# A change to a kernel

A Trainium2 kernel in Tile. Each change is traced through the code before it is run; then its result is given, and at the end why.

## The inputs

From the reference program:

~~~python
D_MODEL = 2048
BATCH = 1
SEQ = 256
DEPTH = 1
CHUNK = 64
SB_HEADS = 8
SB_HEAD_DIM = 128
SB_WIDTH = SB_HEADS * SB_HEAD_DIM
Q_BLOCK = 128
SGU_GROUPS = 8
SGU_GROUP_DIM = 128
SGU_WIDTH = SGU_GROUPS * SGU_GROUP_DIM
SGU_BLOCK = 128
N_BRANCHES = 2
IN_COLS = 3 * SB_WIDTH + 2 * SGU_WIDTH + N_BRANCHES * D_MODEL
N_GROUPS = 4
EXPERTS_PER_GROUP = 8
N_EXPERTS = N_GROUPS * EXPERTS_PER_GROUP
TOP_K_INNER = 2
D_EXPERT = 512
EXPERT_BLOCK = 128
LN_EPS = 1e-5
DEEPNORM_ALPHA = (2.0 * DEPTH) ** 0.25
DEEPNORM_BETA = (8.0 * DEPTH) ** -0.25
kernel_name = "chunk_causal_hybrid_sb_sgu_hmoe_deepnorm"
_drawn_inputs = setup_inputs
def setup_inputs(seed: int = 0) -> dict:
    key = jax.random.key(seed)
    ks = jax.random.split(key, 24)
    f32 = jnp.float32
    d = D_MODEL
    def nrm(k, shape, scale):
        return jax.random.normal(k, shape, f32) * scale
    return {
        "x": nrm(ks[0], (BATCH, SEQ, d), 1.0),
        "c": nrm(ks[1], (BATCH, d), 1.0),
        "w_ada": nrm(ks[2], (DEPTH, d, 6 * d), d ** -0.5),
        "b_ada": nrm(ks[3], (DEPTH, 6 * d), 0.01),
        "w_in": nrm(ks[4], (DEPTH, d, IN_COLS), d ** -0.5),
        "sgu_w": nrm(ks[5], (DEPTH, SGU_GROUPS, SGU_BLOCK, SGU_BLOCK), 0.5 * SGU_BLOCK ** -0.5),
        "sgu_b": 1.0 + nrm(ks[6], (DEPTH, SGU_GROUPS, SGU_BLOCK), 0.02),
        "sgu_ln_g": 1.0 + nrm(ks[7], (DEPTH, SGU_WIDTH), 0.02),
        "sgu_ln_b": nrm(ks[8], (DEPTH, SGU_WIDTH), 0.02),
        "w_proj_a": nrm(ks[9], (DEPTH, SB_WIDTH, d), SB_WIDTH ** -0.5),
        "w_proj_b": nrm(ks[10], (DEPTH, SGU_WIDTH, d), SGU_WIDTH ** -0.5),
        "w_out": nrm(ks[11], (DEPTH, d, d), DEEPNORM_BETA * d ** -0.5),
        "ln1_g": 1.0 + nrm(ks[12], (DEPTH, d), 0.02),
        "ln1_b": nrm(ks[13], (DEPTH, d), 0.02),
        "w_group": nrm(ks[14], (DEPTH, d, N_GROUPS), d ** -0.5),
        "b_group": nrm(ks[15], (DEPTH, N_GROUPS), 0.01),
        "w_router": nrm(ks[16], (DEPTH, d, N_EXPERTS), d ** -0.5),
        "b_router": nrm(ks[17], (DEPTH, N_EXPERTS), 0.01),
        "w_gate": nrm(ks[18], (DEPTH, N_EXPERTS, d, D_EXPERT), d ** -0.5),
        "w_up": nrm(ks[19], (DEPTH, N_EXPERTS, d, D_EXPERT), d ** -0.5),
        "w_down": nrm(ks[20], (DEPTH, N_EXPERTS, D_EXPERT, d), DEEPNORM_BETA * D_EXPERT ** -0.5),
        "ln2_g": 1.0 + nrm(ks[21], (DEPTH, d), 0.02),
        "ln2_b": nrm(ks[22], (DEPTH, d), 0.02),
    }
def setup_inputs(seed=0):
    import zlib
    import numpy as np
    out = dict(_drawn_inputs(seed))
    spreads = {}
    factors = {'b_ada': 4.654,
     'sgu_b': 8.0,
     'sgu_ln_g': 36.078,
     'sgu_ln_b': 36.112,
     'b_group': 64.0,
     'b_router': 19.984,
     'ln2_g': 7.489,
     'ln2_b': 7.803}
    for name, (base, spread) in spreads.items():
        noise = np.random.default_rng([zlib.crc32(name.encode()), seed]).standard_normal(out[name].shape)
        drawn = base * np.exp(spread * noise) if base else spread * noise
        out[name] = __import__('jax').numpy.asarray(drawn.astype(out[name].dtype))
    for name, factor in factors.items():
        out[name] = (out[name] * factor).astype(out[name].dtype)
    return out
~~~

## The kernel

This version passes the check below. Parts that the changes do not touch are left out, as marked.

~~~python
import math
from contextlib import ExitStack
import concourse.bass as bass
import concourse.tile as tile
from concourse import mybir
from concourse._compat import with_exitstack
F32 = mybir.dt.float32
F32R = mybir.dt.float32r
I32 = mybir.dt.int32
AF = mybir.ActivationFunctionType
ALU = mybir.AluOpType
AX = mybir.AxisListType
D = 2048
KT = 16
NT = 2
T = 256
H = 8
G = 8
NE = 32
EPS = 1e-5
ALPHA = 2.0 ** 0.25
FAR = 1000.0
NST = 4
NW = 6
NM8 = 8
NMORE = 2
ADA3 = (2, 1, 0, 0, 1, 1, 0, 1, 1, 1)
ADAM = (1, 1, 1, 1, 1, 1, 1, 1, 2, 1, 1, 1, 1, 1, 1, 1)
ADAO = (1, 1, 1, 1)
PACE0 = (2, 2, 0, 0, 0, 0, 0, 0, 0, 0)
PACE1 = (1, 1, 1, 0, 1, 1, 1, 2, 1, 0)
PACE2 = (0, 2, 2, 1, 1, 0, 1, 1, 1, 0)
# ... lines 33 to 38 stand in the diff
    nc = tc.nc
    E = mybir.EngineType
    ctx.enter_context(tc.manual_schedule(engines={E.SP, E.Pool}))
    cp = ctx.enter_context(tc.tile_pool(name="consts", bufs=1))
    wk = ctx.enter_context(tc.tile_pool(name="work", bufs=1))
    ps = ctx.enter_context(tc.tile_pool(name="psum", bufs=1, space=bass.MemoryType.PSUM))
    V, S, P, TE = nc.vector, nc.scalar, nc.gpsimd, nc.tensor
    def m8(name, dt=F32):
        return wk.tile([128, D], dt, name=name, tag="m8", bufs=NM8)
    def w8(name, dt=F32):
        return wk.tile([128, D], dt, name=name, tag="w", bufs=NW)
    def k4(name, dt=F32):
        return wk.tile([128, 1024], dt, name=name, tag="k4", bufs=1)
    def k2(name, dt=F32):
        return wk.tile([128, 512], dt, name=name, tag="k2", bufs=4)
    def k1(name, dt=F32):
        return wk.tile([128, 256], dt, name=name, tag="k1", bufs=5)
    def pa(name):
        return ps.tile([128, 512], F32, name=name, tag="pa", bufs=4)
    def pb(name):
        return ps.tile([128, 512], F32, name=name, tag="pb", bufs=4)
    def blocks(t, n=4):
        return [t[:, 512 * i:512 * (i + 1)] for i in range(n)]
    def row_bcast(v):
        return bass.AP(tensor=v.tensor, offset=v.offset, ap=[[0, 128], [1, D]])
    ring = [cp.tile([128, D], F32, name=f"ring{i}") for i in range(NST)]
    at = [0]
    def chunk(src, cond=None):
        t = ring[at[0] % len(ring)]
        at[0] += 1
        dst = t if len(src.shape) == 2 else t.rearrange("p (a b) -> p a b", a=src.shape[1])
        if cond is None:
            nc.sync.dma_start(dst, src)
        else:
            nc.sync.dma_start(dst, src, cond=cond)
        return t
    cact = cp.tile([128, KT], F32, name="cact")
    S.dma_start(cact, c_t)
    bcol = cp.tile([128, 6 * KT], F32, name="bcol")
    S.dma_start(bcol, b_adac)
    brc = cp.tile([36, 1], F32, name="brc")
    S.dma_start(brc, b_r)
    lnc = cp.tile([128, 2, G], F32, name="lnc")
    S.dma_start(lnc, sgu_ln)
    wr = cp.tile([128, KT, 36], F32, name="wr")
    S.dma_start(wr, w_r)
    l1c = cp.tile([128, 3, KT], F32, name="l1c")
    S.dma_start(l1c[:, 0:2], ln1_c)
    ones = cp.tile([128, 128], F32, name="ones")
    V.memset(ones, 1.0)
    V.memset(l1c[:, 2:3], 1.0)
    before = cp.tile([128, 128], F32, name="before")
    P.affine_select(before, ones, [[1, 128]], ALU.is_gt, 0.0, base=0, channel_multiplier=-1)
    notbefore = cp.tile([128, 128], F32, name="notbefore")
    V.tensor_scalar(notbefore, before, -1.0, 1.0, op0=ALU.mult, op1=ALU.add)
    ident = cp.tile([128, 128], F32, name="ident")
    P.affine_select(ident, ones, [[1, 128]], ALU.is_equal, 0.0, base=0, channel_multiplier=-1)
    quart = cp.tile([128, 1], F32, name="quart")
    V.memset(quart, 0.0)
    for r in range(4):
        V.memset(quart[32 * r:32 * r + 1], 1.0)
    eps = cp.tile([128, 1], F32, name="eps")
    V.memset(eps, EPS)
    desc = cp.tile([128, 8], F32, name="desc")
    P.iota(desc, pattern=[[-1, 8]], base=8, channel_multiplier=0, allow_small_or_imprecise_dtypes=True)
    slotc = cp.tile([128, 11], F32, name="slotc")
    V.memset(slotc, -1.0)
    for r in range(4):
        P.iota(slotc[32 * r:32 * r + 32, 0:1], pattern=[[0, 1]], base=0, channel_multiplier=1,
               allow_small_or_imprecise_dtypes=True)
    for h in range(2):
        P.iota(slotc[64 * h:64 * h + 64, 1 + h:9:2], pattern=[[64, 4]], base=32, channel_multiplier=1,
               allow_small_or_imprecise_dtypes=True)
        P.iota(slotc[64 * h:64 * h + 64, 9 + h:10 + h], pattern=[[0, 1]], base=0, channel_multiplier=1,
# ... lines 113 to 120 stand in the diff
    ecol = cp.tile([32, 2], F32, name="ecol")
    P.iota(ecol, pattern=[[0, 2]], base=0, channel_multiplier=1, allow_small_or_imprecise_dtypes=True)
    V.memset(erow[:, 0:1], 1e6)
    V.memset(ecol[0:1, 1:2], 1e6)
    csg = cp.tile([128, KT], F32, name="csg")
    S.activation(csg, cact, AF.Silu)
    V.tensor_scalar(bcol[:, KT:2 * KT], bcol[:, KT:2 * KT], 1.0, None, op0=ALU.add)
    V.tensor_scalar(bcol[:, 4 * KT:5 * KT], bcol[:, 4 * KT:5 * KT], 1.0, None, op0=ALU.add)
    def stats(parts, name):
        st = wk.tile([128, 4, 6], F32, name=f"st_{name}", tag="st", bufs=4)
        for i, p in enumerate(parts):
            V.bn_stats(st[:, i], p)
        return moments(st, len(parts), name)
    def moments(st, n, name):
        mv = wk.tile([128, 4], F32, name=f"mv_{name}", tag="mv", bufs=4)
        V.bn_aggr(mv[:, 0:2], st[:, :n])
# ... lines 137 to 140 left out
    def turn_x():
        X = []
        for n in range(NT):
            t = m8(f"x{n}")
            nc.sync.dma_start(t, x[n * 128:(n + 1) * 128])
            X.append(t)
        for n in range(NT):
            mv = stats(blocks(X[n]), f"x{n}")
            V.tensor_scalar(X[n], X[n], mv[:, 0:1], mv[:, 2:3], op0=ALU.subtract, op1=ALU.mult)
        for kp in range(8):
            pt = pb(f"pt{kp}")
            for k in range(2):
                for n in range(NT):
                    TE.transpose(pt[:, k * 256 + n * 128:k * 256 + (n + 1) * 128],
                                 X[n][:, (2 * kp + k) * 128:(2 * kp + k + 1) * 128], ident)
            S.copy(nT[kp // 4][:, (kp % 4) * 512:(kp % 4 + 1) * 512], pt)
    def split(w):
        wh, wl = w8("wh", F32R), w8("wl", F32R)
        S.copy(wh, w)
        V.tensor_sub(wl, w, wh)
        return wh, wl
    def split_out(dh, dl, src):
        S.copy(dh, src)
        V.tensor_sub(dl, src, dh)
    def mm3(acc, lh, ll, rh, rl, first, last):
        TE.matmul(acc, lh, rh, start=first, stop=False)
        TE.matmul(acc, lh, rl, start=False, stop=False)
        TE.matmul(acc, ll, rh, start=False, stop=last)
    big = wk.tile([128, KT * SLOTS], F32R, name="hT", tag="big", bufs=1)
    hh, hl = big[:, :2 * D], big[:, 2 * D:4 * D]
    def hT(part, kt, c0=0, c1=256):
        return part[:, kt * 256 + c0:kt * 256 + c1]
    w_at = [0]
    def in_chunk():
        i = w_at[0]
        w_at[0] += 1
        return split(chunk(w_in[i]))
    def row_part(accs, parts, kts, w, c0, first, last):
        wh, wl = parts
        for k, kt in enumerate(kts):
            s = slice(k * w + c0, k * w + c0 + 512)
# ... lines 182 to 184 left out
    def col_part(accs, parts, kts, w, c0):
        wh, wl = parts
        for t in range(4):
            for k, kt in enumerate(kts):
                s = slice(k * w + c0 + t * 128, k * w + c0 + (t + 1) * 128)
                mm3(accs[t // 2][:, (t % 2) * 256:(t % 2 + 1) * 256], wh[:, s], wl[:, s], hT(hh, kt), hT(hl, kt),
                    k == 0, kt == kts[-1])
    def col_tile(name, parts=None):
        wh, wl = parts or in_chunk()
        acc = pa(name)[:, :256]
        for kt in range(KT):
            s = slice(kt * 128, (kt + 1) * 128)
            mm3(acc, wh[:, s], wl[:, s], hT(hh, kt), hT(hl, kt), kt == 0, kt == KT - 1)
        return acc
    cols = {n: cp.tile([128, KT], F32, name=n) for n in ("sh1", "sc1", "sh2", "sc2")}
    def ada_part(v, src, k0, wd):
        pg = pb(f"pg{v}")
        comp = k2(f"comp{v}")[:, :wd]
        for i, a in enumerate(src):
            w = chunk(a)
            for k in range(D // wd):
                kt = D // wd * i + k
                col, ws = csg[:, kt:kt + 1], w[:, wd * k:wd * (k + 1)]
# ... lines 208 to 240 left out
    def in_stage(kts):
        w = D // len(kts)
        first, last = kts[0] == 0, kts[-1] == KT - 1
        for kt in kts:
# ... lines 245 to 247 left out
        for dst in (None, sut, qT, kT_, vtv):
            for g in range(2):
                c0 = g * 512 % w
# ... lines 251 to 264 left out
    gate1, gate2 = [None], [None]
# ... lines 266 to 304 left out
    def grow(extra):
        nonlocal ring
        r = at[0] % len(ring)
        ring = ring[r:] + ring[:r] + extra
        at[0] = 0
    def shrink(gone):
        nonlocal ring
        r = at[0] % len(ring)
        ring = [t for t in ring[r:] + ring[:r] if not any(t is g for g in gone)]
        at[0] = 0
# ... lines 315 to 328 left out
    nc.sync.dma_start(bsg, bass.AP(tensor=sgu_b.tensor, offset=sgu_b.offset, ap=[[0, 128], [1, 1024]]))
# ... lines 330 to 393 left out
    def head_sum(b):
        for i in range(2):
            zs, sp = tall[b][i], tall[b][2 + i]
# ... lines 397 to 419 left out
    heads.enter_context(tc.manual_schedule(engines={E.PE, E.Activation, E.DVE}))
# ... lines 421 to 441 left out
    for sg in kept:
# ... lines 443 to 446 left out
    def mT(part, kt, c0=0, c1=256):
# ... lines 448 to 458 left out
        for b, (oh, ol, sg) in enumerate(((oah, oal, sa), (obh, obl, sb))):
# ... lines 460 to 468 left out
    big = wk.tile([128, KT * SLOTS], F32, name="tl", tag="big", bufs=1)
    t_ = [big[:, n * D:(n + 1) * D] for n in range(NT)]
# ... lines 471 to 482 left out
    st1 = [wk.tile([128, 4, 6], F32, name=f"st_t{n}", tag="st", bufs=4) for n in range(NT)]
    def residual(g, n, acc):
        s = slice(g * 512, (g + 1) * 512)
        y = k2("yt")
        V.tensor_mul(y, acc, g1[:, s])
        V.scalar_tensor_tensor(t_[n][:, s], t_[n][:, s], ALPHA, y, op0=ALU.mult, op1=ALU.add)
        V.bn_stats(st1[n][:, g], t_[n][:, s])
    plT = pb("plT")[:36, :256]
    def turn(kp):
        pt = pb(f"ptr{kp}")
        for k in range(2):
            for n in range(NT):
                TE.transpose(pt[:, k * 256 + n * 128:k * 256 + (n + 1) * 128],
                             t_[n][:, (2 * kp + k) * 128:(2 * kp + k + 1) * 128], ident)
        tT = k2("tT")
        S.copy(tT, pt)
        return tT
    def route(kp, tT):
        for k in range(2):
            kt = 2 * kp + k
            TE.matmul(plT, wr[:, kt], tT[:, k * 256:(k + 1) * 256], start=kt == 0, stop=kt == KT - 1)
    c4 = cp.tile([36, 4], F32, name="c4")
    rowc = cp.tile([128, 4, 36], F32, name="rowc")
    def fold_shift():
        pr0 = pb("pr0")
        for kt in range(KT):
            TE.matmul(pr0[:36, 0:1], wr[:, kt], cols["sh2"][:, kt:kt + 1], start=kt == 0, stop=kt == KT - 1)
        V.tensor_add(c4[:, 3:4], pr0[:36, 0:1], brc)
        V.tensor_mul(wr, wr, cols["sc2"][:, :, None].to_broadcast([128, KT, 36]))
    def fold_scale():
        pr1 = pb("pr1")
        for kt in range(KT):
            TE.matmul(pr1[:36, 0:3], wr[:, kt], l1c[:, :, kt], start=kt == 0, stop=kt == KT - 1)
        V.tensor_copy(c4[:, 0:3], pr1[:36, 0:3])
        V.tensor_mul(wr, wr, l1c[:, 1, :, None].to_broadcast([128, KT, 36]))
    def fold_rows():
        prc = pb("prc")
        for i in range(4):
            TE.transpose(prc[:, i * 64:i * 64 + 36], c4[:, i:i + 1].to_broadcast([36, 128]), ident[:36, :36])
        V.tensor_copy(rowc, prc[:, :256].rearrange("p (i e) -> p i e", i=4)[:, :, :36])
    for g in range(4):
        accs = [pa(f"y{g}{n}") for n in range(NT)]
        for q in range(4):
            wh, wl = split(chunk(w_o[g * 4 + q]))
            for n in range(NT):
                for k in range(4):
                    kt = 4 * q + k
                    s = slice(k * 512, (k + 1) * 512)
                    mm3(accs[n], mT(mh, kt, n * 128, n * 128 + 128), mT(ml, kt, n * 128, n * 128 + 128),
                        wh[:, s], wl[:, s], kt == 0, kt == KT - 1)
# ... lines 533 to 542 left out
                route(kp, turn(kp))
    ctx.enter_context(tc.manual_schedule(engines={E.PE, E.Activation, E.DVE}))
    xa = [w8(f"xa{n}") for n in range(NT)]
    nh = [m8(f"nh{n}", F32R) for n in range(NT)]
    nl = [m8(f"nl{n}", F32R) for n in range(NT)]
    nst = at[0] % NST
    ring = ring[nst:] + ring[:nst]
    ring += [w8(f"ringw{i}") for i in range(4)] + [m8(f"ringm{i}") for i in range(4)]
    at[0] = 0
    def sources(e):
        return [w_gu[e, c] for c in range(8)] + [w_down[e, j * 128:(j + 1) * 128] for j in range(4)]
    def load(src, cond=None, new=()):
        t = [chunk(a, None if c in new else cond) for c, a in enumerate(src)]
        return t[:8], t[8:]
    def some(i):
        return nc.sync.value_load(cnt[:1, CS + i:CS + i + 1], min_val=0, max_val=T) > 0
# ... lines 559 to 565 stand in the diff
        c = wk.tile([128, 8], F32, name=f"sc{n}", tag=f"sc{n}")
        V.scalar_tensor_tensor(xa[n], xa[n], mv[:, 2:3], l1b, op0=ALU.mult, op1=ALU.add, accum_out=c[:, 0:1])
        V.tensor_scalar(c[:, 1:2], c[:, 0:1], -1.0 / D, None, op0=ALU.mult)
        V.scalar_tensor_tensor(c[:, 6:7], mv[:, 0:1], -1.0, mv[:, 2:3], op0=ALU.mult, op1=ALU.mult)
        sc[n] = (mv, c)
    def norm_b(n):
        c = sc[n][1]
        S.activation(nh[n], xa[n], AF.Square, bias=c[:, 1:2], accum_out=c[:, 2:3])
        S.activation(c[:, 3:4], c[:, 2:3], AF.Sqrt, bias=eps, scale=1.0 / D)
    def norm_c(n):
        mv, c = sc[n]
        V.reciprocal(c[:, 4:5], c[:, 3:4])
        V.tensor_mul(c[:, 5:6], c[:, 1:2], c[:, 4:5])
    def normed(n, dst):
        c = sc[n][1]
        S.activation(dst, xa[n], AF.Identity, bias=c[:, 5:6], scale=c[:, 4:5])
    def part(n):
        mv, c = sc[n]
        V.scalar_tensor_tensor(tmp[:, n], rowc[:, 1], c[:, 6:7], rowc[:, 0], op0=ALU.mult, op1=ALU.add)
        V.scalar_tensor_tensor(tmp[:, n], rowc[:, 2], c[:, 1:2], tmp[:, n], op0=ALU.mult, op1=ALU.add)
        V.scalar_tensor_tensor(lg[:, n], pl[:, n * 64:n * 64 + 36], mv[:, 2:3], tmp[:, n], op0=ALU.mult, op1=ALU.add)
    def rt(shape, name):
        return wk.tile([128] + shape, F32, name=name, tag=name)
    lg = rt([NT, 36], "lg")
    pp = rt([2, NT, NE], "pp")
    rw = rt([2, NT, NE], "rw")
    tmp = pp.rearrange("p a n e -> p (a n e)")[:, :NT * 36].rearrange("p (n e) -> p n e", n=NT)
# ... lines 593 to 595 left out
    mvs.append(moments(st1[1], 4, "t1"))
# ... lines 597 to 601 left out
    lT = k1("lT")
    S.copy(lT[:36], plT)
    pl = pb("pl")
    for n in range(NT):
        TE.transpose(pl[:, n * 64:n * 64 + 36], lT[:36, n * 128:(n + 1) * 128], ident[:36, :36])
    ioslot = k2("ioslot")
    P.iota(ioslot, pattern=[[1, 512]], base=0, channel_multiplier=0, allow_small_or_imprecise_dtypes=True)
    norm_b(0)
    norm_a(1, mvs[1])
    norm_b(1)
    norm_c(0)
    part(0)
    part(1)
    c = sc[0][1]
    V.tensor_scalar(t_[0], xa[0], c[:, 1:2], c[:, 4:5], op0=ALU.add, op1=ALU.mult)
    norm_c(1)
# ... lines 618 to 625 stand in the diff
    V.memset(eh[:, 2:3], 0.0)
    def first_max(vals, w, name):
        m = rt([NT, 1], name + "m")
        V.tensor_reduce(m, vals, axis=AX.X, op=ALU.max)
        oh = rt([NT, w], name + "o")
        V.tensor_tensor(oh, vals, m.to_broadcast([128, NT, w]), op=ALU.is_equal)
        V.tensor_mul(oh, oh, desc[:, None, :w].to_broadcast([128, NT, w]))
        f = rt([NT, 1], name + "f")
        V.tensor_reduce(f, oh, axis=AX.X, op=ALU.max)
        V.tensor_tensor(oh, oh, f.to_broadcast([128, NT, w]), op=ALU.is_equal)
        return m, oh
    gl = lg[:, :, 0:4]
    gm, go = first_max(gl, 4, "g")
    gob = go[:, :, :, None].to_broadcast([128, NT, 4, 8])
    el = rw[:, 0].rearrange("p n (g e) -> p n g e", g=4)
    V.tensor_mul(el, lg[:, :, 4:36].rearrange("p n (g e) -> p n g e", g=4), gob)
    ig = rt([NT, 8], "ig")
    V.tensor_reduce(ig, el.rearrange("p n g e -> p n e g"), axis=AX.X, op=ALU.add)
    m1, o1 = first_max(ig, 8, "e1")
    ig2 = rt([NT, 8], "ig2")
    V.scalar_tensor_tensor(ig2, o1, -1e30, ig, op0=ALU.mult, op1=ALU.add)
    m2, o2 = first_max(ig2, 8, "e2")
    ee = rt([2, NT, NE], "ee")
    for k, o in ((0, o1), (1, o2)):
        V.tensor_tensor(ee[:, k].rearrange("p n (g e) -> p n g e", g=4), gob,
                        o[:, :, None, :].to_broadcast([128, NT, 4, 8]), op=ALU.mult)
    V.tensor_add(eh[:, 0:2], ee[:, 0], ee[:, 1])
    pcn = pb("pcn")[:NE, :128]
    for n in range(NT):
        TE.matmul(pcn, eh[:, n], ones, start=n == 0, stop=n == NT - 1)
    cntT = k1("cntT")[:NE, :128]
    V.tensor_copy(cntT, pcn)
    pk = pb("pk")
    TE.matmul(pk[:, :96], before, eh.rearrange("p a e -> p (a e)"), start=True, stop=False, skip_group_check=True)
    TE.matmul(pk[:, 32:64], ones, eh[:, 0], start=False, stop=False, skip_group_check=True)
    TE.matmul(pk[:, :96], cntT, before[:NE, None, :NE].to_broadcast([NE, 3, NE]), start=False, stop=True,
              skip_group_check=True)
    for n in range(NT):
        TE.matmul(pk[:, 96:128], ones, eh[:, n], start=n == 0, stop=n == NT - 1, skip_group_check=True)
    ge = rt([NT, 4], "ge")
    V.tensor_tensor(ge, gl, gm.to_broadcast([128, NT, 4]), op=ALU.subtract)
    S.activation(ge, ge, AF.Exp)
    w2 = rt([NT, 1], "w2")
    V.tensor_sub(w2, m2, m1)
    S.activation(w2, w2, AF.Exp)
    for n in range(NT):
        S.activation(xa[n], xa[n], AF.Copy, scale=ALPHA)
    pos = pk[:, :64].rearrange("p (n e) -> p n e", n=NT)
    for k in range(2):
        V.tensor_mul(pp[:, k], ee[:, k], pos)
    p2 = rt([2, NT], "p2")
    V.tensor_reduce(p2, pp, axis=AX.X, op=ALU.add)
    hot = k4("hot", F32R)
    for n in range(NT):
        ht = k2("ht")
# ... lines 681 to 696 stand in the diff
    V.scalar_tensor_tensor(kc[:, 0:1], cntT[:, 0:1], float(NE), ecol[:, 1:2], op0=ALU.mult, op1=ALU.subtract)
    V.tensor_tensor(srt[:, 0], pk[:NE, 64:96], ident[:NE, :NE], op=ALU.mult)
    V.tensor_scalar(kr, kr, kc[:, 0:1], None, op0=ALU.is_gt)
    V.tensor_reduce(kc[:, 2:3], srt[:, 0], axis=AX.X, op=ALU.add)
    V.tensor_reduce(kc[:, 1:2], kr, axis=AX.X, op=ALU.add)
    for j, v in ((1, kc[:, 2:3]), (0, cntT[:, 0:1]), (2, ecol[:, 0:1])):
        V.tensor_scalar(srt[:, j], place, kc[:, 1:2], v, op0=ALU.is_equal, op1=ALU.mult)
# ... lines 704 to 712 stand in the diff
        for n in range(NT):
            TE.matmul(pg, nh[n][:, s], hot[:, n * 512:(n + 1) * 512], start=n == 0, stop=False)
            TE.matmul(pg, nl[n][:, s], hot[:, n * 512:(n + 1) * 512], start=False, stop=n == NT - 1)
        if kt % 2:
            V.tensor_scalar(xs[:, kt, :512], pg, cols["sc2"][:, kt:kt + 1], cols["sh2"][:, kt:kt + 1], op0=ALU.mult,
                            op1=ALU.add)
        else:
            S.activation(xs[:, kt, :512], pg, AF.Identity, bias=cols["sh2"][:, kt:kt + 1],
                         scale=cols["sc2"][:, kt:kt + 1])
    rwe = k2("rwe")
    rwT = k2("rwT")
    def weights():
        pg_ = rt([NT, 1], "pgrp")
        V.tensor_reduce(pg_, ge, axis=AX.X, op=ALU.add)
        V.reciprocal(pg_, pg_)
        w1 = rt([NT, 1], "w1")
        V.tensor_scalar(w1, w2, 1.0, None, op0=ALU.add)
# ... lines 730 to 732 left out
        V.tensor_mul(pp[:, 0], ee[:, 0], w1.to_broadcast([128, NT, NE]))
        V.tensor_mul(pp[:, 1], ee[:, 1], w2.to_broadcast([128, NT, NE]))
        V.tensor_add(rw[:, 1], pp[:, 0], pp[:, 1])
        far = rt([NT, NE], "far")
        V.tensor_scalar(far, eh[:, 0:2], -FAR, FAR, op0=ALU.mult, op1=ALU.add)
        V.tensor_tensor(far, far, first[:, None, :].to_broadcast([128, NT, NE]), op=ALU.subtract)
        V.tensor_tensor(rw[:, 0], pos, far, op=ALU.add)
    def weights_turned():
        prt = pb("prt")
        for a in range(2):
            for n in range(NT):
                TE.transpose(prt[:32, a * 256 + n * 128:a * 256 + (n + 1) * 128], rw[:, a, n], ident)
        V.tensor_copy(rwe[:32], prt[:32, :])
        pro = pb("pro")
        TE.matmul(pro[:32], srt[:, 3], rwe[:32], start=True, stop=True)
        V.tensor_copy(rwT[:32], pro[:32, :])
    misc, y4 = m8("misc"), m8("y4")
    g64 = misc[:, :1024].rearrange("p (b c) -> p b c", b=2)
    xnb = [misc[:, 1024 + 512 * i:1536 + 512 * i].rearrange("p (k s) -> p k s", k=KT) for i in range(2)]
    ring[8:8] = [m8(f"ringl{i}") for i in range(2)]
    at[0] = 0
    def gate2_halves():
        for b in range(2):
            for h in range(2):
# ... lines 757 to 838 stand in the diff
        if rep == 128:
            lhs = lhs.to_broadcast([32, 128])
        else:
            t = k1("selt")[:32, :128]
            V.tensor_copy(t.rearrange("p (e s) -> p e s", s=rep), lhs[:, :, None].to_broadcast([32, c1 - c0, rep]))
            lhs = t
        TE.matmul(psl, lhs, rwT[:32], start=True, stop=True)
# ... lines 846 to 910 stand in the diff
                s = xa[n][:, 512 * b:512 * (b + 1)]
# ... lines 912 to 957 stand in the diff
    V.scalar_tensor_tensor(mv[:, 1], m12[:, 0], 1.0 / D, nsh, op0=ALU.mult, op1=ALU.add)
    V.tensor_scalar(mv[:, 0], m12[:, 0], 1.0 / D, None, op0=ALU.mult)
    V.tensor_mul(mv[:, 1], mv[:, 1], mv[:, 1])
    V.scalar_tensor_tensor(mv[:, 2], m12[:, 1], 1.0 / D, mv[:, 1], op0=ALU.mult, op1=ALU.subtract)
    S.activation(mv[:, 3], mv[:, 2], AF.Sqrt, bias=eps)
    for n in range(NT):
        for b in range(4):
            t = xa[n][:, 512 * b:512 * (b + 1)]
            V.scalar_tensor_tensor(t, t, mv[:, 0, n:n + 1], l2g[b], op0=ALU.subtract, op1=ALU.mult)
            if n == 0 and b == 0:
                V.reciprocal(mv[:, 3], mv[:, 3])
            V.scalar_tensor_tensor(t, t, mv[:, 3, n:n + 1], l2b[b], op0=ALU.mult, op1=ALU.add)
            if b % 2:
                nc.sync.dma_start(out[n * 128:(n + 1) * 128, 512 * b - 512:512 * (b + 1)],
                                  xa[n][:, 512 * b - 512:512 * (b + 1)])
def _lay(i):
# ... lines 974 to 977 left out
    def turned(c0, n):
        return w[:, c0:c0 + n * 128].reshape(16, 128, n, 128).transpose(2, 1, 0, 3).reshape(n, 128, 2048)
    def rows(m, c0, n):
        return m[:, c0:c0 + n * 512].reshape(4, 4, 128, n, 512).transpose(3, 0, 2, 1, 4).reshape(n * 4, 128, 2048)
# ... lines 982 to 984 left out
    first = np.stack([rows(w, c, 1) for c in (4096, 4608, 3072, 3584, 0, 512, 1024, 1536, 2048, 2560)], 1)[1:]
# ... lines 986 to 989 left out
    gu = np.stack([a("w_gate")[0], a("w_up")[0]], 2)
    gu = gu.reshape(32, 8, 2, 128, 2, 512).transpose(0, 1, 3, 2, 4, 5).reshape(32, 8, 128, 2048)
# ... lines 992 to 996 left out
    arrays = dict(
        x=a("x")[0], c_t=a("c")[0].reshape(16, 128).T, w_ada1=wa1, w_ada2=wa2, b_ada=a("b_ada")[0],
        b_adac=a("b_ada")[0].reshape(96, 128).T, w_in=w_in,
        sgu_wt=a("sgu_w")[0].transpose(2, 0, 1), sgu_b=a("sgu_b")[0],
        sgu_ln=np.stack([a("sgu_ln_g")[0], a("sgu_ln_b")[0]]).reshape(2, 8, 128).transpose(2, 0, 1),
        w_pr=pr, w_o=rows(a("w_out")[0], 0, 4), w_r=w_r,
        b_r=np.concatenate([a("b_group")[0], a("b_router")[0]])[:, None], w_gu=gu, w_down=a("w_down")[0],
        ln1_c=np.stack([a("ln1_b")[0].reshape(16, 128), a("ln1_g")[0].reshape(16, 128)]).transpose(2, 0, 1),
        ln1_g=a("ln1_g")[0], ln1_b=a("ln1_b")[0], ln2_g=a("ln2_g")[0], ln2_b=a("ln2_b")[0])
    return {n: np.ascontiguousarray(v) for n, v in arrays.items()}
def kernel(**inputs):
# ... lines 1008 to 1011 left out
    args = [nc.dram_tensor(n, v.shape, mybir.dt.from_np(v.dtype), kind="ExternalInput").ap()
            for n, v in arrays.items()]
    args.append(nc.dram_tensor("out_0", (256, 2048), F32, kind="ExternalOutput").ap())
# ... lines 1015 to 1018 left out
~~~

## The check

Each version is built for the chip and then run in the instruction-level simulator with its race detector on. The run must end, and the outputs must be finite and agree with the reference within bounds. A version can fail by a data race, a semaphore race, a deadlock, NaN or inf, wrong values, a read of memory that it has not written, or a refusal by the build. The simulator fills memory that was never written with NaN and refuses most reads of bytes that still belong to an earlier tile. Tile gives a tile its slot at its first write; tiles of one tag take their slots in the order in which the code first writes them, while other ready work may be reordered; a deadlock over slots is found when the kernel is built.

## Change 1, to the kernel above

~~~diff
--- before.py
+++ after.py
@@ -33,6 +33,7 @@
 PACE3 = (1, 1, 2, 0, 2, 0, 1, 1, 1, 0)
 HEADA = (1,) * 8
 SLOTS = 512 + 64
+WIDE = range(2, 26, 4)
 @with_exitstack
 def trunk_kernel(ctx, tc, x, c_t, w_ada1, w_ada2, b_ada, b_adac, w_in, sgu_wt, sgu_b, sgu_ln, w_pr, w_o, w_r, b_r,
                  w_gu, w_down, ln1_c, ln1_g, ln1_b, ln2_g, ln2_b, out):
@@ -113,8 +114,9 @@
                allow_small_or_imprecise_dtypes=True)
     place = cp.tile([32, NE], F32, name="place")
     V.memset(place[:, 0:1], NE - 1.0)
-    for c0, c1, st, base in ((1, 17, 2, 8), (2, 18, 2, 0), (17, 32, 1, 16)):
-        P.iota(place[:, c0:c1:st], pattern=[[1, (c1 - c0) // st]], base=base, channel_multiplier=0,
+    for c0, c1, st, base, by in ((1, 2, 1, 6, 1), (2, 26, 4, 0, 1), (3, 27, 4, 7, 3), (4, 27, 4, 8, 3), (5, 27, 4, 9, 3),
+                                 (26, 32, 1, 25, 1)):
+        P.iota(place[:, c0:c1:st], pattern=[[by, (c1 - c0 + st - 1) // st]], base=base, channel_multiplier=0,
                allow_small_or_imprecise_dtypes=True)
     erow = cp.tile([32, NE], F32, name="erow")
     P.iota(erow, pattern=[[1, NE]], base=0, channel_multiplier=0, allow_small_or_imprecise_dtypes=True)
@@ -559,7 +561,9 @@
     def load_place(i):
         e = nc.sync.value_load(cnt[:1, ES + i:ES + i + 1], min_val=0, max_val=NE - 1)
         return load([a.rearrange("a p c -> (a p) c") for a in sources(bass.ds(e, 1))], some(i), (8, 9) if i == 1 else ())
-    first_weights = load(sources(0))
+    w0 = sources(0)
+    first_weights = load(w0[7::-1] + w0[8:])
+    first_weights = first_weights[0][::-1], first_weights[1]
     sc = [None, None]
     def norm_a(n, mv):
         V.scalar_tensor_tensor(xa[n], t_[n], mv[:, 0:1], l1g, op0=ALU.subtract, op1=ALU.mult)
@@ -618,8 +622,6 @@
     normed(0, nh[0])
     normed(1, nh[1])
     normed(1, t_[1])
-    for n in range(NT):
-        P.tensor_sub(nl[n], t_[n], nh[n])
     for n in range(NT):
         V.scalar_tensor_tensor(lg[:, n], lg[:, n], sc[n][1][:, 4:5], rowc[:, 3], op0=ALU.mult, op1=ALU.add)
     eh = rt([3, NE], "eh")
@@ -681,16 +683,10 @@
         V.tensor_scalar(ht, ioslot, p2[:, 0, n:n + 1], None, op0=ALU.is_equal)
         V.scalar_tensor_tensor(hot[:, n * 512:(n + 1) * 512], ioslot, p2[:, 1, n:n + 1], ht, op0=ALU.is_equal,
                                op1=ALU.add)
-    cnt = cp.tile([128, 5 * NE + 1], I32, name="cnt")
-    CS, FS, ES = 2 * NE + 1, 3 * NE + 1, 4 * NE + 1
-    V.tensor_copy(cnt[:, :NE], pk[:, 96:128])
-    V.tensor_copy(cnt[:, NE + 1:CS], pk[:, 64:96])
+    cnt = cp.tile([128, 5 * NE + 7], I32, name="cnt")
+    CS, FS, ES, LS, AS, VM, WS = 0, NE, 2 * NE, 3 * NE, 4 * NE, 5 * NE, 5 * NE + 1
     first = rt([NE], "first")
     V.tensor_copy(first, pk[:, 64:96])
-    mc = rt([1], "mc")
-    V.tensor_reduce(mc, pk[:, 96:128], axis=AX.X, op=ALU.max)
-    V.scalar_tensor_tensor(mc, pk[:, 96:97], 64.0, mc, op0=ALU.add, op1=ALU.max)
-    V.tensor_copy(cnt[:, NE:NE + 1], mc)
     kr, kc = bcol[:32, :NE], bcol[:32, NE:NE + 4]
     srt = notbefore[:32].rearrange("p (a e) -> p a e", a=4)
     V.scalar_tensor_tensor(kr, pk[:NE, 96:128], float(NE), erow, op0=ALU.mult, op1=ALU.subtract)
@@ -704,9 +700,23 @@
     V.tensor_scalar(srt[:, 3], place, kc[:, 1:2], None, op0=ALU.is_equal)
     psrt = pb("psrt")
     TE.matmul(psrt[:, :96], ones[:NE], srt[:, 0:3].rearrange("p a e -> p (a e)"), start=True, stop=True)
-    V.tensor_copy(cnt[:, CS:], psrt[:, :96])
-    xs = wk.tile([128, KT, SLOTS], F32, name="xs", tag="big", bufs=1)
-    P.memset(xs[:, :, 512:], 0.0)
+    V.tensor_copy(cnt[:, :3 * NE], psrt[:, :96])
+    V.tensor_scalar(cnt[:, WS:WS + 6], psrt[:, NE + 2:NE + 26:4], 32.0, 512.0, op0=ALU.add, op1=ALU.min)
+    xs = big.rearrange("p (k s) -> p k s", k=KT)
+    def low(i):
+        for n in range(NT):
+            s = slice(512 * i, 512 * (i + 1))
+            V.tensor_sub(nl[n][:, s], t_[n][:, s], nh[n][:, s])
+    def left_over():
+        lv = pp[:, 0]
+        V.tensor_scalar(lv[:, 0], cnt[:, CS:CS + NE], 32.0, None, op0=ALU.is_gt)
+        V.memset(lv[:, 0, 2:26:4], 0.0)
+        V.tensor_scalar(lv[:, 1], cnt[:, CS:CS + NE], 96.0, None, op0=ALU.is_gt)
+        V.tensor_copy(cnt[:, LS:LS + NE], lv[:, 0])
+        V.tensor_add(lv[:, 1], lv[:, 1], lv[:, 0])
+        V.tensor_copy(cnt[:, AS:AS + NE], lv[:, 1])
+        V.tensor_reduce(lv[:, 0, 0:1], lv[:, 1], axis=AX.X, op=ALU.max)
+        V.tensor_copy(cnt[:, VM:VM + 1], lv[:, 0, 0:1])
     def gather(kt):
         pg = pb("pgat")
         s = slice(kt * 128, (kt + 1) * 128)
@@ -757,82 +767,75 @@
                 j = 2 * b + h
                 for r in range(2):
                     S.copy(g64[64 * h + 32 * r:64 * h + 32 * r + 32, b], gate2[0][32 * j:32 * j + 32, :])
-    P.memset(y4, 0.0)
     xw = k4("xw").rearrange("p (k s) -> p k s", k=KT)
     def slot_rows(psl, col, sl=None):
         sl = k1("sl") if sl is None else sl
         V.tensor_scalar(sl, psl[:, :256], slotc[:, col:col + 1], None, op0=ALU.is_equal)
         V.tensor_mul(sl, sl, psl[:, 256:])
         return sl
-    def add_rows(sl, y, done=None):
+    def add_rows(sl, y):
         for n in range(NT):
             for j in range(4):
                 po = pb("po")
                 TE.matmul(po, sl(j)[:, n * 128:(n + 1) * 128], y(j), start=True, stop=True)
                 s = xa[n][:, 512 * j:512 * (j + 1)]
                 V.tensor_add(s, s, po)
-                if done:
-                    done(n, j, s)
-    def expert(gu, dn, narrow=None, wide=None, before_c=None, own=None):
-        if wide:
-            pw = pa("pguw")
-        if narrow:
-            pn = pa("pgun")
-        for c in range(8):
-            w = gu[c].rearrange("p (k a f) -> p k a f", k=2, a=2)
+    def act(p, w, own=None):
+        sg, hb, hbT = [own[:, 256 * i:256 * (i + 1)] for i in range(3)] if own is not None else \
+            (k1("sg"), k1("hb"), k1("hbT"))
+        S.activation(sg[:, :w], p[:, :w], AF.Silu)
+        V.tensor_mul(hb[:, :w], sg[:, :w], p[:, w:2 * w])
+        pt = pa("ptr")
+        for i in range(w // 128):
+            TE.transpose(pt[:, i * 128:(i + 1) * 128], hb[:, i * 128:(i + 1) * 128], ident)
+        S.copy(hbT[:, :w], pt[:, :w])
+        return hbT
+    def gate_up(gu, c, k):
+        return gu[c].rearrange("p (k a f) -> p k a f", k=2, a=2)[:, k]
+    def narrow(gu, dn, rows, el, order=range(8), before_c=None, between=None):
+        pn = pa("pgun")
+        for i, c in enumerate(order):
             if before_c:
-                before_c(c)
+                before_c(i)
             for k in range(2):
                 kt = 2 * c + k
-                st, sp = kt == 0, kt == KT - 1
-                if narrow:
-                    for j in range(4):
-                        TE.matmul(pn[32 * j:32 * j + 32, :256].rearrange("p (a f) -> p a f", a=2), narrow[0][:, kt],
-                                  w[:, k, :, 128 * j:128 * (j + 1)], start=st, stop=sp)
-                if wide:
-                    for j in range(2):
-                        TE.matmul(pw[64 * j:64 * j + 64, :].rearrange("p (a f) -> p a f", a=2), xw[:, kt],
-                                  w[:, k, :, 256 * j:256 * (j + 1)], start=st, stop=sp)
-        def act(p, w):
-            sg, hb, hbT = [own[0][:, 256 * i:256 * (i + 1)] for i in range(3)] if own else \
-                (k1("sg"), k1("hb"), k1("hbT"))
-            S.activation(sg[:, :w], p[:, :w], AF.Silu)
-            V.tensor_mul(hb[:, :w], sg[:, :w], p[:, w:2 * w])
-            pt = pa("ptr")
-            for i in range(w // 128):
-                TE.transpose(pt[:, i * 128:(i + 1) * 128], hb[:, i * 128:(i + 1) * 128], ident)
-            S.copy(hbT[:, :w], pt[:, :w])
-            return hbT
-        if narrow:
-            hn = act(pn, 128)
-            pdn = pa("pdn")
-        if wide:
-            hw = act(pw, 256)
-            pdw = [pa(f"pdw{b}") for b in range(2)]
-        def down(j, n):
-            return dn[j][:, 512 * n:512 * (n + 1)]
+                w = gate_up(gu, c, k)
+                for j in range(4):
+                    TE.matmul(pn[32 * j:32 * j + 32, :256].rearrange("p (a f) -> p a f", a=2), rows[:, kt],
+                              w[:, :, 128 * j:128 * (j + 1)], start=i + k == 0, stop=i + k == 8)
+        hn = act(pn, 128)
+        pdn = pa("pdn")
         for j in range(4):
-            if narrow:
-                for n in range(4):
-                    TE.matmul(pdn[32 * n:32 * n + 32, :], hn[:, 32 * j:32 * j + 32], down(j, n), start=j == 0, stop=j == 3)
-            if wide:
-                l = hw[:, (j % 2) * 128 + 64 * (j // 2):(j % 2) * 128 + 64 * (j // 2) + 64]
-                for n in range(4):
-                    TE.matmul(pdw[n // 2][64 * (n % 2):64 * (n % 2) + 64, :], l, down(j, n), start=j == 0, stop=j == 3)
-        if narrow:
-            el = narrow[1]
             for n in range(4):
-                V.tensor_mul(y4[32 * el:32 * el + 32, 512 * n:512 * (n + 1)], pdn[32 * n:32 * n + 32, :],
-                             gate2[0][32 * n:32 * n + 32, :])
-        if wide:
-            ys = []
-            for b in range(2):
-                y = own[1][:, 512 * b:512 * (b + 1)] if own else k2("yw")
-                V.tensor_mul(y, pdw[b], g64[:, b])
-                ys.append(y)
-            psl = wide[0]()
-            sl = [slot_rows(psl, wide[1] + h, own and own[0][:, 1024 + 256 * h:1280 + 256 * h]) for h in range(2)]
-            add_rows(lambda j: sl[j % 2], lambda j: ys[j // 2])
+                TE.matmul(pdn[32 * n:32 * n + 32, :], hn[:, 32 * j:32 * j + 32], dn[j][:, 512 * n:512 * (n + 1)],
+                          start=j == 0, stop=j == 3)
+        if between:
+            between()
+        for n in range(4):
+            V.tensor_mul(y4[32 * el:32 * el + 32, 512 * n:512 * (n + 1)], pdn[32 * n:32 * n + 32, :],
+                         gate2[0][32 * n:32 * n + 32, :])
+    def wide(gu, dn, rows, col, own=None):
+        psl = rows()
+        sl = [slot_rows(psl, col + h, own and own[0][:, 1024 + 256 * h:1280 + 256 * h]) for h in range(2)]
+        pw = pa("pguw")
+        for kt in range(KT):
+            w = gate_up(gu, kt // 2, kt % 2)
+            for j in range(2):
+                TE.matmul(pw[64 * j:64 * j + 64, :].rearrange("p (a f) -> p a f", a=2), xw[:, kt],
+                          w[:, :, 256 * j:256 * (j + 1)], start=kt == 0, stop=kt == KT - 1)
+        hw = act(pw, 256, own and own[0])
+        pdw = [pb(f"pdw{b}") for b in range(2)]
+        for j in range(4):
+            l = hw[:, (j % 2) * 128 + 64 * (j // 2):(j % 2) * 128 + 64 * (j // 2) + 64]
+            for n in range(4):
+                TE.matmul(pdw[n // 2][64 * (n % 2):64 * (n % 2) + 64, :], l, dn[j][:, 512 * n:512 * (n + 1)],
+                          start=j == 0, stop=j == 3)
+        ys = []
+        for b in range(2):
+            y = own[1][:, 512 * b:512 * (b + 1)] if own else k2("yw")
+            V.tensor_mul(y, pdw[b], g64[:, b])
+            ys.append(y)
+        add_rows(lambda j: sl[j % 2], lambda j: ys[j // 2])
     def sel_rows(c0, c1, rep):
         psl = pb("psl")
         lhs = ident[:32, c0:c1]
@@ -846,65 +849,71 @@
         return psl
     def rows0(c):
         if c == 0:
-            gather(0)
-            gather(1)
+            low(3)
+            gather(15)
+            gather(14)
+            low(2)
+        if c in (1, 2):
+            low(2 - c)
+        if c == 3:
+            P.memset(xs[:, :, 512:], 0.0)
+            P.memset(y4, 0.0)
         if c < 7:
-            gather(2 * c + 2)
-            gather(2 * c + 3)
+            gather(13 - 2 * c)
+            gather(12 - 2 * c)
         if c == 2:
             weights()
         if c == 5:
             weights_turned()
-    def leftovers(vm):
-        r, own = ring[2:], ring[:2]
-        def rest(e, t, rows, i):
-            off = 32 + 64 * i
-            f = nc.vector.value_load(cnt[:1, bass.ds(e + NE + 1, 1)], min_val=0, max_val=512 - off - 1)
-            V.tensor_copy(xw, xs[:, :, bass.ds(f + off, 64)])
-            expert(t[:8], t[8:], None, (rows, 1 + 2 * i), own=own)
-        with tc.If(vm > 96):
-            v0 = nc.values_load(cnt[:1, 0:1], min_val=0, max_val=T)
-            with tc.If(v0 > 32):
-                for t, src in zip(r, sources(0)):
-                    nc.sync.dma_start(t, src)
-                rest(0, r, lambda: sel_rows(0, 1, 128), 0)
-            with tc.For_i(0, NE, 1) as e:
-                ve = nc.values_load(cnt[:1, bass.ds(e, 1)], min_val=0, max_val=T)
-                with tc.If(ve > 96):
-                    for t, src in zip(r, sources(bass.ds(e, 1))):
-                        nc.sync.dma_start(t, src.rearrange("a p c -> (a p) c"))
-                    rc = wk.tile([128, 2, NT], F32, name="rc", tag="rc")
-                    V.tensor_copy(rc, rw[:, :, :, bass.ds(e, 1)].rearrange("p a n e -> p a (n e)"))
-                    def rows():
-                        psl = pb("pslf")
-                        for n in range(NT):
-                            for a in range(2):
-                                TE.transpose(psl[:, a * 256 + n * 128:a * 256 + (n + 1) * 128],
-                                             rc[:, a, n:n + 1].to_broadcast([128, 128]), ident)
-                        return psl
-                    rest(e, r, rows, 1)
-                    with tc.If(ve > 160):
-                        rest(e, r, rows, 2)
-                        with tc.If(ve > 224):
-                            rest(e, r, rows, 3)
-            for n in range(NT):
-                for b in range(4):
-                    s = xa[n][:, 512 * b:512 * (b + 1)]
-                    V.tensor_reduce(s12[:, 0, n, b:b + 1], s, axis=AX.X, op=ALU.add)
-                    squares(n, b, s, pb("sq"))
-    expert(*first_weights, (xs[:, :, :32], 0), before_c=rows0)
+        if c == 6:
+            left_over()
+    def leftovers():
+        r, own = ring, (y4, misc[:, 1024:])
+        with tc.For_i(0, NE, 1) as i:
+            va = nc.values_load(cnt[:1, bass.ds(i + AS, 1)], min_val=0, max_val=2)
+            with tc.If(va > 0):
+                es = nc.sync.value_load(cnt[:1, bass.ds(i + ES, 1)], min_val=0, max_val=NE - 1)
+                for t, src in zip(r, sources(bass.ds(es, 1))):
+                    nc.sync.dma_start(t, src.rearrange("a p c -> (a p) c"))
+                ev = nc.vector.value_load(cnt[:1, bass.ds(i + ES, 1)], min_val=0, max_val=NE - 1)
+                rc = wk.tile([128, 2, NT], F32, name="rc", tag="rc")
+                V.tensor_copy(rc, rw[:, :, :, bass.ds(ev, 1)].rearrange("p a n e -> p a (n e)"))
+                def rows():
+                    psl = pb("pslf")
+                    for n in range(NT):
+                        for a in range(2):
+                            TE.transpose(psl[:, a * 256 + n * 128:a * 256 + (n + 1) * 128],
+                                         rc[:, a, n:n + 1].to_broadcast([128, 128]), ident)
+                    return psl
+                def rest(j):
+                    off = 32 + 64 * j
+                    f = nc.vector.value_load(cnt[:1, bass.ds(i + FS, 1)], min_val=0, max_val=512 - off - 1)
+                    V.tensor_copy(xw, xs[:, :, bass.ds(f + off, 64)])
+                    wide(r[:8], r[8:], rows, 1 + 2 * j, own=own)
+                vl = nc.values_load(cnt[:1, bass.ds(i + LS, 1)], min_val=0, max_val=1)
+                with tc.If(vl > 0):
+                    rest(0)
+                vc = nc.values_load(cnt[:1, bass.ds(i + CS, 1)], min_val=0, max_val=T)
+                with tc.If(vc > 96):
+                    rest(1)
+                    with tc.If(vc > 160):
+                        rest(2)
+                        with tc.If(vc > 224):
+                            rest(3)
+        for n in range(NT):
+            for b in range(4):
+                s = xa[n][:, 512 * b:512 * (b + 1)]
+                V.tensor_reduce(s12[:, 0, n, b:b + 1], s, axis=AX.X, op=ALU.add)
+                squares(n, b, s, pb("sq"))
+    narrow(*first_weights, xs[:, :, :32], 0, order=range(7, -1, -1), before_c=rows0)
     gate2_halves()
-    l2r = wr.rearrange("p k e -> p (k e)")[:8, :512]
-    S.dma_start(l2r[0:4], ln2_g.rearrange("(r c) -> r c", r=4))
-    S.dma_start(l2r[4:8], ln2_b.rearrange("(r c) -> r c", r=4))
     s12 = bcol[:, 40:56].rearrange("p (a n b) -> p a n b", a=2, n=NT)
     nsh = bcol[:, 56:58]
     for n in range(NT):
         V.tensor_scalar(nsh[:, n:n + 1], sc[n][1][:, 1:2], ALPHA, None, op0=ALU.mult)
     def squares(n, b, s, to):
         S.activation(to, s, AF.Square, bias=nsh[:, n:n + 1], accum_out=s12[:, 1, n, b:b + 1])
-    def add_four(q):
-        sl = slot_rows(sel_rows(4 * q, 4 * q + 4, 32), 0)
+    def add_four(sl):
         for n in range(NT):
             for b in range(4):
                 po = pb("po")
@@ -912,46 +921,49 @@
                 TE.matmul(po, sl[:, n * 128:(n + 1) * 128], y4[:, 512 * b:512 * (b + 1)], start=True, stop=True)
                 V.scalar_tensor_tensor(s, po, 1.0, s, op0=ALU.mult, op1=ALU.add, accum_out=s12[:, 0, n, b:b + 1])
                 squares(n, b, s, po)
-    for i in range(1, NE):
-        q, el = i // 4, i % 4
+    ENG = (E.PE, E.Activation, E.DVE)
+    def at_place(i, sl=None):
         gu, dn = load_place(i)
         f = nc.gpsimd.value_load(cnt[:1, FS + i:FS + i + 1], min_val=0, max_val=512)
         P.tensor_copy(xnb[i % 2], xs[:, :, bass.ds(f, 32)])
-        narrow = (xnb[i % 2], el)
-        v = nc.values_load(cnt[:1, CS + i:CS + i + 1], engines=(E.PE, E.Activation, E.DVE), min_val=0, max_val=T)
-        if el == 0:
-            vq = v
-        def rows_from(r):
-            f = nc.vector.value_load(cnt[:1, FS + i:FS + i + 1], min_val=0, max_val=512 - r - 1)
-            V.tensor_copy(xw, xs[:, :, bass.ds(f + r, 64)])
-        def its_rows():
-            return sel_rows(i, i + 1, 128)
-        with tc.If(v > 32) as many:
-            with tc.If(v > 64) as most:
-                rows_from(32)
-                expert(gu, dn, narrow, (its_rows, 1))
-            with most.Else():
-                rows_from(0)
-                V.memset(y4[32 * el:32 * el + 32], 0.0)
-                expert(gu, dn, None, (its_rows, 9))
-        with many.Else():
-            with tc.If(v > 0):
-                expert(gu, dn, narrow)
-        if i == 3:
-            add_four(0)
-        elif el == 3:
-            with tc.If(vq > 0):
-                add_four(q)
-    vm = nc.values_load(cnt[:1, NE:NE + 1], min_val=0, max_val=T + 64)
+        if i not in WIDE:
+            narrow(gu, dn, xnb[i % 2], i % 4)
+            return
+        f = nc.gpsimd.value_load(cnt[:1, WS + i // 4:WS + i // 4 + 1], min_val=32, max_val=512)
+        P.tensor_copy(xw, xs[:, :, bass.ds(f, 64)])
+        v = nc.values_load(cnt[:1, CS + i:CS + i + 1], engines=ENG, min_val=0, max_val=T)
+        def more_rows():
+            with tc.If(v > 32):
+                wide(gu, dn, lambda: sel_rows(i, i + 1, 128), 1)
+        narrow(gu, dn, xnb[i % 2], i % 4, between=more_rows)
+    def group(q):
+        for i in range(max(1, 4 * q), 4 * q + 3):
+            at_place(i)
+        sl = slot_rows(sel_rows(4 * q, 4 * q + 4, 32), 0)
+        at_place(4 * q + 3)
+        add_four(sl)
+    l2 = []
+    def load_l2():
+        nonlocal ring
+        for v in (ln2_g, ln2_b):
+            l2.append(chunk(row_bcast(v)))
+        r = at[0] % len(ring)
+        ring = ring[r:] + ring[:r - 2]
+        at[0] = 0
+    for q in range(8):
+        if q == 7:
+            load_l2()
+        if q < 6:
+            group(q)
+            continue
+        v = nc.values_load(cnt[:1, CS + 4 * q:CS + 4 * q + 1], min_val=0, max_val=T)
+        with tc.If(v > 0, label=f"four{q}"):
+            group(q)
+    vm = nc.values_load(cnt[:1, VM:VM + 1], min_val=0, max_val=2)
     S.activation(dummy, eps, AF.Sqrt)
-    leftovers(vm)
-    def l2_rows(pool, r):
-        p = [pool("l2") for b in range(4)]
-        for b in range(4):
-            TE.matmul(p[b], ident[:8, r + b:r + b + 1].to_broadcast([8, 128]), l2r, start=True, stop=True)
-        return p
-    l2g = l2_rows(pa, 0)
-    l2b = l2_rows(pb, 4)
+    with tc.If(vm > 0, label="left"):
+        leftovers()
+    l2g, l2b = [blocks(t) for t in l2]
     m12 = bcol[:, 58:62].rearrange("p (a n) -> p a n", a=2)
     V.tensor_reduce(m12, s12, axis=AX.X, op=ALU.add)
     mv = bcol[:, 64:72].rearrange("p (a n) -> p a n", a=4)
~~~

### Trace

1. Hunks in order.
- `WIDE` = places 2, 6, 10, 14, 18, 22.
- `place`: new iota segments.
- First weights: the eight gate/up chunks load in reverse.
- The Pool `tensor_sub` into `nl` goes; `low(i)` on DVE replaces it.
- `cnt` is re-laid to 167 columns: CS 0, FS 32, ES 64, LS 96, AS 128, VM 160, WS 161.
- `xs` becomes a view of `big` instead of a new tile; `left_over` is new.
- `expert` splits into `narrow`, `wide`, `act`; `pdw` moves from tag pa to pb.
- `rows0` gathers from kt 15 down, with the two memsets moved to c == 3.
- `leftovers` becomes one loop over places.
- `group`/`at_place` replace the branch tree; only quads 6 and 7 are under an If.
- LN2 rows come by DMA into two ring tiles.

2. `place`. Column 0 holds 31 and column 1 holds 6. Columns 2..22 by 4: (24+3)//4 = 6 values, 0..5. Columns 3..23: 7, 10, .., 22. Columns 4..24: 8, .., 23. Columns 5..25: 9, .., 24, six each. Columns 26..31: 25..30. This is a permutation of 0..31 and each slice length equals its iota count. Expert 0, with key lowered by 1e6, still has rank 31 and place 0.

3. First weights. `load(w0[7::-1] + w0[8:])` returns chunks 7..0 first, and `first_weights[0][::-1]` restores `gu[c]` = chunk c. Twelve chunks go into a 12-tile ring, so `at` = 12; then two tiles are inserted at 8 and `at` = 0. Place 1 uses slots 0..11, and indices 8 and 9 load without a condition, exactly the two never-written tiles. Slots 12 and 13 hold old down chunks. A skipped conditional load therefore leaves finite weights.

4. Does the view `xs` overwrite `t_` before `low` reads it? `big` has 9216 columns; `t_[0]` is 0..2047, `t_[1]` 2048..4095. `gather(kt)` writes kt*576 .. kt*576+511. Trips: c=0 runs low(3), gathers 15, 14, low(2), gathers 13, 12. c=1: low(1), gathers 11, 10. c=2: low(0), gathers 9, 8, the lowest column being 4608. c=3: the memset of tails, then gathers 7, 6; gather 7 starts at 4032, inside `t_[1]`. Every read of `t_` is already issued, and because it is one tile the dependency tracker sees the write after the read. gather(15) needs `nl` columns 1920..2047, from low(3); gather(11) needs 1408..1535, from low(2). c=6 does gathers 1 and 0. All sixteen tails and bodies are written before place 1 reads them.

5. Place 0 order. `order=range(7, -1, -1)`: i=0 uses kt 14, 15; i=1 uses 12, 13; i=7 uses 0, 1. `start=i + k == 0` holds only for the first, and `i + k == 8` only for i=7, k=1. Each j writes its own quadrant, so the four starts clear different zero regions.

6. m8 slots, 8 in all: four `ringm`, `nh0`, `nh1`, `nl0`, `nl1`. `P.memset(y4, 0.0)` now stands at c == 3, while its slot frees only after the last gathers. Does Pool hold up the gathers? The tail memset precedes it on Pool, and nothing the gathers need follows it there. The `nl` first writes come in low(3), before `y4`'s. The gathers finish on PE, freeing four slots for `y4`, `misc`, `ringl0`, `ringl1`. No cycle appears.

7. `cnt` values. `srt` order is counts, firsts, expert numbers, so `cnt[:, :96]` fits CS, FS, ES. WS: `NE + 2:NE + 26:4` is 34, 38, .., 54, six columns into 161..166, with minimum 32 and maximum 512, matching `min_val=32, max_val=512`; 512+64 = 576 = SLOTS. DVE reads one PSUM input.

8. `left_over` reuses `pp[:, 0]` at c == 6, after `weights()` at c == 2 consumed it. LS is count > 32 with the WIDE places zeroed; AS = LS + (count > 96) lies in 0..2; VM is its maximum. A WIDE place with 33..96 rows is covered by `wide(..., 1)`, slots 32..95; larger ones reach `rest(1)` onward. Place 0 is handled through LS. No row is missed or added twice.

9. Pools in `wide` inside `between`. pa: `pdn` live, then `pguw` and `ptr`, three of four. pb: `psl` ends with `sl`; then two `pdw`, then `po`. k1: two `sl` plus `sg`, `hb`, `hbT` makes five of five. Is another k1 live there? The quad's `sl` is written only after place 4q+2 and the previous one is read by the previous `add_four`; `hn` has had its last read. Five suffice. k2: `rwT`, the tile of `gate2[0]` and two `yw`, four of four. k4: `xw` follows `hot`, whose readers are the gathers.

10. Places with zero count in quads 0..5 now run anyway on stale finite weights. Selection by `is_equal` gives zero rows since unselected tokens sit near FAR, so garbage times zero is zero. Quad 6 starts at rank 23 and holds 23, 24, 25, 26; quad 7 holds 27..30. Ranks descend by count, so an empty first place implies the others are empty. If skipped, `s12` keeps the sums of the last `add_four` run, and `xa` has not changed since.

11. `load_l2`. Before q == 7, places 1..27 took 324 chunks; plus two is 326, and 326 % 14 = 4. `ring[4:] + ring[:2]` is twelve tiles without slots 2 and 3, the two just loaded. The r = 0 fault of `ring[:r - 2]` does not arise. Quad 7 and `leftovers` use these twelve, and `zip(r, sources)` fills all of them.

12. `leftovers` scratch: `y4[:, :768]`, `y4[:, 1024:1536]` and `misc[:, 1024:]`, whose earlier users (`add_four`, `xnb`) stand before it; `g64` is columns 0..1023, untouched. Offsets f+off stay within 576. Sums are recomputed afterwards.

13. Engines. More-rows' If is loaded for PE, ACT and DVE, and its body has only those. Quad Ifs load all engines, as SP and Pool work inside. Whether `label=` is accepted cannot be settled from the printed lines. LN2 operands are SBUF blocks, legal on DVE.

14. Weighing: no fault was followed to an end. The riskiest new access is the gather into the bytes of `t_`, closed by `low(2 - c)` at c == 2, before gather 7. Residual risk is in builder behaviour around the conditional quads and the full k1 pool. A pass is the forecast.

Verdict before the run: it passes the check (chance of passing: 77 in 100).

### Result

The version passed the check.

## Why change 1 passed

A near version deadlocked:

~~~text
DeadlockException: Deadlock detected!
Tile nl1_6352 (needed by I-6539, InstTensorTensor from kernel.py::709) is waiting for a slot of tag 'm8' of pool 'work' (bufs=8); all of that tag's slots are held by nh0_6349, nh1_6350, nl0_6351, ringm0_6357, ringm1_6358, ringm2_6359, ringm3_6360, y4_6532.
If the tiles on a line above must be live at the same time, raise bufs= for their tag or give some of them another tag.
  line 1027, in kernel: with tile.TileContext(nc) as tc:
~~~

From that version to this one:

~~~diff
--- before.py
+++ after.py
@@ -768,5 +768,4 @@
                 for r in range(2):
                     S.copy(g64[64 * h + 32 * r:64 * h + 32 * r + 32, b], gate2[0][32 * j:32 * j + 32, :])
-    P.memset(y4, 0.0)
     xw = k4("xw").rearrange("p (k s) -> p k s", k=KT)
     def slot_rows(psl, col, sl=None):
@@ -859,4 +858,5 @@
         if c == 3:
             P.memset(xs[:, :, 512:], 0.0)
+            P.memset(y4, 0.0)
         if c < 7:
             gather(13 - 2 * c)
~~~

The easiest place to break is tag `m8`, which has 8 slots. Four hold `ringm0` to `ringm3`, and `nh0`, `nh1`, `nl0`, `nl1` take the rest until the last gathers have read them. The rule stands under "The check": a tile takes its slot at its first write, and tiles of one tag are first written in code order.

Before change 1, `P.tensor_sub(nl[n], t_[n], nh[n])` stood well ahead of `P.memset(y4, 0.0)`, so both `nl` tiles had their slots first. Change 1 moves that first write into `low(3)`, inside `rows0`. In the near version `P.memset(y4, 0.0)` still stood before `xw`, ahead of `low(3)`. The message shows the outcome: `y4` and `nl0` hold slots, and `nl1`, needed by an `InstTensorTensor`, which is the `V.tensor_sub` of `low`, waits for one. The gathers need `nl1`, so `nh0`, `nh1` and `nl0` are never released, and `y4` is needed until much later.

Here the memset stands under `if c == 3:`, after the first writes of both `nl` tiles. It waits on Pool until `gather(0)` at `c == 6`, and no gather needs anything queued behind it there. The four freed slots then serve `y4`, `misc`, `ringl0` and `ringl1`.

On a chip. No chip run of this version is shown, and a pass in the simulator leaves that open.

The trace in hindsight. The forecast was right. Step 6 decided it: it counts the eight `m8` tiles, puts the `nl` first writes before `y4`'s, and checks that Pool does not hold up the gathers. Step 14 ranks the gather into the bytes of `t_` as the riskiest access, while the near run broke at the slot order of step 6.

Step 13 left `label=` open because no printed line settles it; the build accepted it. The doubts of step 14 about the conditional quads and the full k1 pool are settled for the build by the pass. Whether the check's inputs ran `leftovers` or skipped quads 6 and 7 is not shown.

To carry over. When a change moves a tile's first write later, list the first writes of every tile of that tag in code order and check that the long-lived tiles that take slots ahead leave enough slots for those whose readers must finish before slots come free.
